# A change to a kernel

A Trainium2 kernel in Tile. Each change is traced through the code before it is run; then its result is given, and at the end why.

## The inputs

From the reference program:

~~~python
D_MODEL = 2048
BATCH = 1
SEQ = 256
DEPTH = 2
CHUNK = 64
Q_BLOCK = 128
MEM_LEN = 256
N_A_LAYERS = DEPTH // 2
N_B_LAYERS = DEPTH - N_A_LAYERS
MIX_WIDTH = D_MODEL
MEM_HEADS = 4
MEM_HEAD_DIM = D_MODEL // 16
MEM_WIDTH = MEM_HEADS * MEM_HEAD_DIM
TOK_WIDTH = MIX_WIDTH - MEM_WIDTH
LRU_WIDTH = TOK_WIDTH
LRU_BLOCKS = 12
LRU_BLOCK_DIM = LRU_WIDTH // LRU_BLOCKS
CONV_WIDTH = 4
LRU_C = 8.0
V_HEAD_DIM = 128
MLA_HEADS = TOK_WIDTH // V_HEAD_DIM
QK_NOPE_DIM = 128
QK_ROPE_DIM = 64
QK_HEAD_DIM = QK_NOPE_DIM + QK_ROPE_DIM
Q_LORA_RANK = 768
KV_LORA_RANK = 512
ROPE_THETA = 10000.0
A_IN_WIDTH = 2 * LRU_WIDTH + MEM_WIDTH
B_IN_WIDTH = Q_LORA_RANK + MEM_WIDTH
D_FF = 4 * D_MODEL
EPS = 1e-6
kernel_name = "yoco_rglru_mla_memory_trunk"
~~~

The reference program's inputs, by name, type and shape:

~~~text
x: float32 [1, 256, 2048]
mem: float32 [1, 256, 2048]
positions: int32 [1, 256]
g_mix_pre: float32 [2, 2048]
g_mix_post: float32 [2, 2048]
g_mlp_pre: float32 [2, 2048]
g_mlp_post: float32 [2, 2048]
g_mem: float32 [2, 2048]
w_mem_k: float32 [2, 2048, 512]
w_mem_v: float32 [2, 2048, 512]
w_o: float32 [2, 2048, 2048]
w_ff1: float32 [2, 2048, 8192]
w_ff2: float32 [2, 8192, 2048]
a_w_in: float32 [1, 2048, 3584]
a_conv_w: float32 [1, 4, 1536]
a_conv_b: float32 [1, 1536]
a_w_rgate: float32 [1, 12, 128, 128]
a_b_rgate: float32 [1, 1536]
a_w_igate: float32 [1, 12, 128, 128]
a_b_igate: float32 [1, 1536]
a_lambda: float32 [1, 1536]
b_w_in: float32 [1, 2048, 1280]
b_g_qa: float32 [1, 768]
b_w_qb: float32 [1, 768, 2304]
kv_g_in: float32 [2048]
kv_w_down: float32 [2048, 576]
kv_g_latent: float32 [512]
kv_w_up: float32 [512, 3072]
~~~

## The kernel

This version passes the check below. Parts that the changes do not touch are left out, as marked.

~~~python
import math
from collections import deque
from contextlib import ExitStack
import concourse.bass as bass
import concourse.tile as tile
from concourse import mybir
from concourse.masks import make_identity
from concourse._compat import with_exitstack
F32 = mybir.dt.float32
F32R = mybir.dt.float32r
I32 = mybir.dt.int32
AF = mybir.ActivationFunctionType
ALU = mybir.AluOpType
AX = mybir.AxisListType
P = 128
T = 256
NT = T // P
D = 2048
KD = D // P
EPS = 1e-6
LRU = 1536
NCH = LRU // P
# ... lines 23 to 26 left out
PARTS = [(0, 512), (512, 512), (1024, 512), (1536, 256), (1792, 256)]
# ... lines 28 to 30 left out
def split_const(x, pieces, bits):
    out = []
    for _ in range(pieces):
        m, e = math.frexp(x)
        top = math.ldexp(math.floor(math.ldexp(m, bits)), e - bits)
        out.append(top)
        x -= top
    out.append(x)
    return out
@with_exitstack
def trunk(ctx: ExitStack, tc: tile.TileContext, a: dict, out: bass.AP):
    nc = tc.nc
    cp = ctx.enter_context(tc.tile_pool(name="cp", bufs=1))
# ... lines 44 to 49 left out
    def enter(name, bufs=1):
        phase.close()
        return phase.enter_context(tc.tile_pool(name=name, bufs=bufs))
# ... lines 53 to 55 left out
    bg = deque()
    active = []
    def advance(e):
        want = next(e[0], 0)
        if want == 0:
            active.remove(e)
        else:
            e[1] = want
    def run(n):
        for e in [e for e in active if e[1] == n]:
# ... lines 66 to 68 left out
        if bg and bg[0] is None:
            if active:
                return
            bg.popleft()
        if bg:
            item = bg.popleft()
# ... lines 75 to 80 stand in the diff
            run(2)
    def aux():
        return ax.tile([P, 512], F32, name="aux", tag="aux")
    def small(n, name):
        return sp.tile([P, n], F32, name=name, tag=name, bufs=4)
    def sums(m, name):
        return sp.tile([P, NT, m], F32, name=name, tag=name, bufs=2)
    def scr(n, name):
        if n <= 256:
            return sp.tile([P, 256], F32, name=name, tag="s256", bufs=6)[:, :n]
        return sp.tile([P, 512], F32, name=name, tag="s512", bufs=5)[:, :n]
    def high(dst_hi, src, g=None):
        if g is None:
            nc.scalar.copy(out=dst_hi, in_=src)
        else:
            nc.scalar.activation(dst_hi, src, AF.Copy, scale=g)
    def low(dst_lo, dst_hi, src, g=None):
        if g is None:
            nc.vector.tensor_tensor(out=dst_lo, in0=src, in1=dst_hi.bitcast(F32), op=ALU.subtract)
        else:
            nc.vector.scalar_tensor_tensor(
                out=dst_lo, in0=src, scalar=g, in1=dst_hi.bitcast(F32), op0=ALU.mult, op1=ALU.subtract
            )
    class Gemm:
        def __init__(self, src, nk, n, kts=None, gain=None, single=0):
            self.src, self.nk, self.n, self.gain, self.groups, self.W = src, nk, n, gain, [], {}
            for kt in range(src.shape[0] // P) if kts is None else kts:
                last = self.groups[-1] if self.groups else None
                if last and len(last) < nk and last[-1] + 1 == kt and len(self.groups) > single:
                    last.append(kt)
                else:
                    self.groups.append([kt])
# ... lines 113 to 115 left out
    load_cap = 1 << 30
    def load():
        nonlocal n_loaded
        G, i = stream[n_loaded]
        ks, n = G.groups[i], G.n
        nk = len(ks)
        raw = wp.tile([P, 1024], F32, name="wraw", tag="wraw", bufs=RAW)[:, : nk * n]
        src = G.src[ks[0] * P : (ks[-1] + 1) * P, :].rearrange("(k p) n -> p k n", p=P)
        nc.sync.dma_start(out=raw.rearrange("p (k n) -> p k n", k=nk), in_=src)
        G.W[i] = raw
        n_loaded += 1
    def convert_high():
        nonlocal n_high
        G, i = stream[n_high]
        raw, ks, n = G.W[i], G.groups[i], G.n
        nk = len(ks)
        hi = wp.tile([P, 1024], F32R, name="whi", tag="whi", bufs=HELD)[:, : nk * n]
        if G.gain is None:
            high(hi, raw)
# ... lines 135 to 143 left out
        (raw, hi), ks, n = G.W[i], G.groups[i], G.n
# ... lines 145 to 163 left out
        return xp.tile([P, 4, 512], F32R, name="X", tag="X")
    def gemm(G, X, bcols=(), a=None, evac_b=None, evac_a=None, pre=None, after=None, halves=None):
# ... lines 166 to 171 left out
        def by_features(i):
            ks, hi, lo = G.W[i]
            for j, b in enumerate(bcols):
                for k, kt in enumerate(ks):
                    Xk = X[kt // 4][:, kt % 4, :]
                    first, last = (i, k) == (0, 0), (i, k) == (last_group, len(ks) - 1)
                    nc.tensor.matmul(psb[j], hi[:, k, b : b + P], Xk, start=first, stop=False)
                    nc.tensor.matmul(psb[j][:, 256:512], lo[:, k, b : b + P], Xk[:, 0:256], start=False, stop=last)
                if i == last_group:
                    evac_b(j, psb[j])
        def by_tokens(t, i):
            ks, hi, lo = G.W[i]
            for k, kt in enumerate(ks):
                Xk = X[kt // 4][:, kt % 4, :]
                xh, xl = Xk[:, t * P : (t + 1) * P], Xk[:, 256 + t * P : 256 + (t + 1) * P]
                first, last = (i, k) == (0, 0) and not (one_bank and t), (i, k) == (last_group, len(ks) - 1)
                kw = dict(skip_group_check=True) if one_bank else {}
                nc.tensor.matmul(psa[t], xh, a(hi[:, k, :]), start=first, stop=False, **kw)
                nc.tensor.matmul(psa[t], xh, a(lo[:, k, :]), start=False, stop=False, **kw)
                nc.tensor.matmul(psa[t], xl, a(hi[:, k, :]), start=False, stop=last, **kw)
                if last and not one_bank:
                    evac_a(t, psa[t])
                elif last and t:
                    for u in range(NT):
                        evac_a(u, psa[u])
        for i, ks in enumerate(groups):
# ... lines 198 to 200 left out
            if pre is not None:
                pre(ks[0])
            if a is not None and i == 0:
                na = a(G.W[0][1][:, 0, :]).free_size()
                one_bank = na <= 256 and halves is None
# ... lines 206 to 211 left out
            if a is not None:
                by_tokens(0, i)
                if halves is None:
                    by_tokens(1, i)
            if halves is None:
# ... lines 217 to 220 left out
        if halves is not None:
            for i in range(len(groups)):
                by_tokens(1, i)
                n_used += 1
                halves(i)
    def join(dst, ps, rows=None):
        c = sp.tile([P, T], F32, name="corr", tag="corr", bufs=4)
        nc.scalar.copy(out=c, in_=ps[:, 256:512])
        if rows is None:
            nc.vector.tensor_tensor(out=dst, in0=ps[:, 0:256], in1=c, op=ALU.add)
        else:
# ... lines 232 to 242 stand in the diff
        junk = sp.tile([P, 512], mybir.dt.bfloat16, name="junk", tag="junk", bufs=1)
        nc.scalar.activation(junk[:, :n], src, AF.Square, accum_out=dst)
    def rstd(dst, ss, n):
        m = dst.free_size()
        v = small(NT, "var")[:, :m]
        nc.vector.tensor_reduce(out=v, in_=ss, axis=AX.X, op=ALU.add)
        nc.vector.tensor_scalar(out=v, in0=v, scalar1=1.0 / n, scalar2=EPS, op0=ALU.mult, op1=ALU.add)
        nc.gpsimd.tensor_tensor(out=dst, in0=v, in1=neghalf[:, :m], op=ALU.pow)
    def turn(X, q, src, gain=None):
        kn = src[0].free_size() // P
        todo = []
        for k0 in range(0, kn, 2):
            ps = aux()
            for k in range(k0, k0 + 2):
                for t in range(NT):
                    c = (k - k0) * T + t * P
                    nc.tensor.transpose(ps[:, c : c + P], src[t][:, k * P : (k + 1) * P], ident)
            if gain is None:
                hi, lo = X[q][:, k0 : k0 + 2, 0:256], X[q][:, k0 : k0 + 2, 256:512]
                todo.append((hi, lo, ps.rearrange("p (k n) -> p k n", k=2), None))
                continue
            for k in range(k0, k0 + 2):
                c = (k - k0) * T
                todo.append((X[q][:, k, 0:256], X[q][:, k, 256:512], ps[:, c : c + T], gain(4 * q + k)))
        for hi, lo, ps, g in todo:
            high(hi, ps, g)
        yield 1
        for hi, lo, ps, g in todo:
            low(lo, hi, ps, g)
    def features(X, src, r, gain):
        n = src.shape[2]
        def one(q):
# ... lines 275 to 282 stand in the diff
    ident = cp.tile([P, P], F32, name="ident")
    make_identity(nc, ident)
    ones = cp.tile([P, P], F32, name="ones")
    nc.gpsimd.memset(ones, 1.0)
    neghalf = cp.tile([P, NT], F32, name="neghalf")
    nc.gpsimd.memset(neghalf, -0.5)
    def rows(srcs, n, name):
        st = scr(P, name + "_st")
# ... lines 291 to 297 stand in the diff
            nc.tensor.transpose(ps[:, :n], st[:n, :], ident[:n, :n])
            nc.vector.tensor_copy(out=pt, in_=ps[:, :n])
        return pt, finish
    by_layer = lambda name: a[name].rearrange("l (k p) -> (l k) p", p=P)
    pM, finish_M = rows([(32, by_layer("g_mem"))], 32, "pM")
    def other_rows():
        pB = rows([(32, by_layer("g_mix_pre")), (32, by_layer("g_mlp_pre")), (16, a["kv_g_in"].rearrange("(k p) -> k p", p=P))], 80, "pB")
        pA = rows(
            [(48, a["a_conv_w"].rearrange("l j (c p) -> (l j c) p", p=P))]
            + [(12, by_layer(name)) for name in ("a_conv_b", "a_b_rgate", "a_b_igate", "a_lambda")]
            + [(6, by_layer("b_g_qa")), (4, a["kv_g_latent"].rearrange("(c p) -> c p", p=P))],
            106, "pA",
        )
        return pB, pA
# ... lines 312 to 318 stand in the diff
        n_, z, u, s2, acc = (cp.tile([P, NCH], F32, name=f"sp{i}") for i in range(5))
        lam = pA[:, 84:96]
# ... lines 321 to 326 stand in the diff
        nc.vector.tensor_tensor(out=s2, in0=z, in1=z, op=ALU.mult)
        nc.vector.tensor_scalar(out=acc, in0=s2, scalar1=1.0 / 17, scalar2=1.0 / 15, op0=ALU.mult, op1=ALU.add)
# ... lines 329 to 338 stand in the diff
    rh_row = cp.tile([P, T], F32, name="rh_row")
    rh = [cp.tile([P, NT], F32, name=f"rh{i}") for i in range(2)]
    mkT = cp.tile([P, MH, T], F32, name="mkT")
    mv = cp.tile([P, NT, 512], F32, name="mv")
    qmT = cp.tile([P, MH, T], F32, name="qmT")
    mem_t = a["mem"].rearrange("b (t p) d -> p (b t) d", p=P)
    x_t = a["x"].rearrange("b (t p) d -> p (b t) d", p=P)
    out_t = out.rearrange("b (t p) d -> p (b t) d", p=P)
    def stats(dst, src):
        ss = sums(4, "ss")
        for t in range(NT):
            for q in range(4):
                sumsq(ss[:, t, q : q + 1], src[:, t, 512 * q : 512 * (q + 1)])
                if q % 2:
                    yield 1
        rstd(dst, ss, D)
    def mem_keys(l, X, **kw):
        def ev(j, ps):
            join(mkT[:, j, :], ps, rmem_row)
        gemm(K[l], X, bcols=(0, 128, 256, 384), evac_b=ev, **kw)
    def mem_values(l, X, **kw):
        def ev(t, ps):
            nc.scalar.activation(mv[:, t, :], ps, AF.Copy, scale=rmem[:, t : t + 1])
        gemm(V[l], X, a=lambda w: w, evac_a=ev, **kw)
    def softmax_rows(e, scores, parts, scale):
        n = len(parts)
        mx, sm, ri = small(n, "mx"), small(n, "sm"), small(n, "ri")
        for i, (lo, hi) in enumerate(parts):
            nc.vector.tensor_reduce(out=mx[:, i : i + 1], in_=scores[:, lo:hi], axis=AX.X, op=ALU.max)
        nc.vector.tensor_scalar(out=mx, in0=mx, scalar1=-scale, scalar2=None, op0=ALU.mult)
        yield 1
        for i, (lo, hi) in enumerate(parts):
            nc.scalar.activation(
                e[:, lo:hi], scores[:, lo:hi], AF.Exp, bias=mx[:, i : i + 1], scale=scale, accum_out=sm[:, i : i + 1]
# ... lines 373 to 377 left out
    def mem_head(hd, X):
        yield 2
        sc = aux()
# ... lines 381 to 384 left out
        e = scr(512, "e")
        yield from softmax_rows(e, sc, ((0, 256), (256, 512)), P**-0.5)
        yield 2
        pt = aux()
        for t in range(NT):
            for m in range(NT):
                nc.tensor.transpose(
                    pt[:, m * T + t * P : m * T + (t + 1) * P], e[:, t * T + m * P : t * T + (m + 1) * P], ident
                )
        ps = scr(512, "pt")
# ... lines 395 to 408 left out
    def mix_out(l, X, phase_name, halves=None, then=None):
        got = []
        ss = sums(len(PARTS), "ssp")
        firsts = iter(PARTS)
        def pre(kt):
            if kt == 8 and not got:
                if l == 1:
                    flush()
                yp = enter(phase_name)
                y = yp.tile([P, NT, D], F32, name="y", tag="y", bufs=1)
                got.extend((y, post_gain(a["g_mix_post"][l : l + 1, :], yp), yp))
        for q, (n0, n) in enumerate(PARTS):
            c = slice(n0, n0 + n)
            last = halves is not None and q == len(PARTS) - 1
            if q == 2 and then is not None:
                then()
            def ev(t, ps):
                y, g, _ = got
                sumsq(ss[:, t, q : q + 1], ps)
                def times_gain(q=q, c=c):
                    if q == 0:
                        yield 1
                    nc.vector.tensor_tensor(out=y[:, t, c], in0=ps, in1=g[:, c], op=ALU.mult)
                if q == 0:
                    bg.append(times_gain())
                else:
                    next(times_gain(), None)
                if last:
                    halves.evac(t, got[0], ss)
            gemm(WO[l][q], X, a=lambda w: w, evac_a=ev, pre=pre, halves=halves.after if last else None)
        return got[0], ss, got[2]
    def add(y, r, t, q):
        c = slice(512 * q, 512 * (q + 1))
        nc.vector.scalar_tensor_tensor(
            out=h[:, t, c], in0=y[:, t, c], scalar=r[:, t : t + 1], in1=h[:, t, c], op0=ALU.mult, op1=ALU.add
        )
    def residual(y, ss, gain, X):
        r = small(NT, "ry")
        def scale():
            rstd(r, ss, D)
            return
            yield
        def one(q):
            for t in range(NT):
                add(y, r, t, q)
            yield 2
            X.append(xtile())
            yield from turn(X, q, [h[:, t, 512 * q : 512 * (q + 1)] for t in range(NT)], gain)
        return [scale()] + [one(q) for q in range(4)]
    class Mixed:
        def __init__(self, gain, X):
            self.gain, self.X, self.r, self.ps = gain, X, small(NT, "ry"), {}
        def evac(self, t, y, ss):
            self.y = y
# ... lines 463 to 481 stand in the diff
                self.X.extend(xtile() for _ in range(4))
                convert_high()
                self.up(0, 0)
                self.up(0, 1)
                feed_low()
                self.up(0, 2)
                self.up(0, 3)
            elif i == 1:
                convert_high()
                self.turn(0, 0)
                self.high(0, 0)
            elif i == 2:
                convert_high()
# ... lines 495 to 507 stand in the diff
            self.turn(1, 1)
            self.high(1, 1)
            self.turn(0, 2)
            yield 1
            self.low(1, 1)
            self.up(1, 2)
            self.high(0, 2)
            yield 2
            self.turn(1, 2)
            self.high(1, 2)
            yield 1
            self.low(0, 2)
            self.low(1, 2)
            self.up(1, 3)
            yield 2
            self.turn(0, 3)
            self.high(0, 3)
            self.turn(1, 3)
            yield 1
            self.low(0, 3)
            self.high(1, 3)
            yield 1
            self.low(1, 3)
# ... lines 531 to 545 stand in the diff
                self.leave(0)
    def mlp(l, X, yp, halves=None, first=(), then=None):
        y = yp.tile([P, NT, D], F32, name="y", tag="y", bufs=1)
        g = post_gain(a["g_mlp_post"][l : l + 1, :], yp)
        ss = sums(len(PARTS), "ssp")
        ss4 = sums(4, "ss4")
        r2 = small(NT, "r2")
        rh = small(NT, "rhm")
# ... lines 554 to 561 stand in the diff
                F.append(xtile())
                def ev(j, ps, F=F[-1]):
                    s = scr(T, "fs")
                    join(s, ps)
                    def square():
                        nc.vector.scalar_tensor_tensor(out=s, in0=s, scalar=0.0, in1=s, op0=ALU.max, op1=ALU.mult)
                        nc.scalar.copy(out=F[:, j, 0:256], in_=s)
                        yield 1
                        nc.vector.tensor_tensor(
                            out=F[:, j, 256:512], in0=s, in1=F[:, j, 0:256].bitcast(F32), op=ALU.subtract
                        )
                    bg.append(square())
                gemm(UP[l][b][c], X, bcols=(0, 128, 256, 384), evac_b=ev)
            return F
        def down(b, F):
            final = b == NB - 1
            parts = PARTS if final and halves is None else BLOCKS
            sq = ss if parts is PARTS else ss4
            for q, (n0, n) in enumerate(parts):
                c = slice(n0, n0 + n)
                last = final and halves is not None and q == 3
                def ev(t, ps):
                    dst = y[:, t, c]
                    if b == 0:
                        nc.scalar.activation(dst, ps, AF.Copy, scale=r2[:, t : t + 1])
                    else:
                        nc.vector.scalar_tensor_tensor(
                            out=dst, in0=ps, scalar=r2[:, t : t + 1], in1=dst, op0=ALU.mult, op1=ALU.add
# ... lines 590 to 600 stand in the diff
        for b in range(NB):
            nxt = up(b + 1) if b + 1 < NB else None
            if nxt is None and then is not None:
                then()
            sq = down(b, F)
            F = nxt
        return y, sq
    mem_x = dp.tile([4, P, 4, 512], F32R, name="mem_x")
    def mem_again(X):
        for q in range(4):
            X.append(xtile())
            nc.gpsimd.dma_start(out=X[-1], in_=mem_x[q])
# ... lines 613 to 617 left out
    def plan_keys(l):
        K[l] = Gemm(a["w_mem_k"][l], 2, 512, gain=g_mem[l])
    def plan_values(l, **kw):
        V[l] = Gemm(a["w_mem_v"][l], 2, 512, gain=g_mem[l], **kw)
    def plan_out(l, kts):
        WO[l] = [Gemm(a["w_o"][l][:, n0 : n0 + n], 1024 // n, n, kts=kts) for n0, n in PARTS]
    def plan_mlp(l, narrow):
        w1, w2 = a["w_ff1"][l], a["w_ff2"][l]
        def up(b):
            UP[l][b] = [Gemm(w1[:, n0 : n0 + 512], 2, 512) for n0 in (b * 1024, b * 1024 + 512)]
        up(0)
        for b in range(NB):
            if b + 1 < NB:
                up(b + 1)
# ... lines 632 to 636 left out
    for g in range(3):
        WX.append(Gemm(wi[:, 512 * g : 512 * (g + 1)], 2, 512))
        WG.append(Gemm(wi[:, LRU + 512 * g : LRU + 512 * (g + 1)], 2, 512))
# ... lines 640 to 644 left out
    WC = [Gemm(wb[:, 384 * c : 384 * (c + 1)], 2, 384, gain=gain_of("mix1")) for c in range(2)]
    WL = [Gemm(a["kv_w_down"][:, 288 * c : 288 * (c + 1)], 3, 288, gain=gain_of("kv")) for c in range(2)]
    WQ.append(Gemm(wb[:, QR : QR + 512], 2, 512, gain=gain_of("mix1")))
    WQB, WKV = [], []
    for g in range(3):
        WQB.append(Gemm(a["b_w_qb"][0][:, 768 * g : 768 * (g + 1)], 1, 768))
# ... lines 651 to 662 stand in the diff
        XM.append(xtile())
        yield from turn(XM, q, chunks[q])
        nc.gpsimd.dma_start(out=mem_x[q], in_=XM[q])
# ... lines 666 to 707 stand in the diff
    convert_high()
# ... lines 709 to 722 stand in the diff
    late.update(mix1=g_mix[1], kv=g_kv)
    conv_w = lambda j, c: pA[:, 12 * j + c : 12 * j + c + 1]
    conv_b, b_r, b_i = col(pA, 48), col(pA, 60), col(pA, 72)
    g_qa, g_lat = col(pA, 96), col(pA, 102)
# ... lines 727 to 740 stand in the diff
        xi = lp.tile([P, 4, T], F32, name="xi", tag="xi", bufs=1)
        st = lp.tile([P, 4, T], F32, name="st", tag="st", bufs=1)
        av = lp.tile([P, 4, T], F32, name="av", tag="av", bufs=1)
        gw = lp.tile([P, 2, 4, P], F32, name="gw", tag="gw", bufs=1)
        nc.gpsimd.dma_start(out=gw[:, 0], in_=a["a_w_rgate"][0, 4 * g : 4 * g + 4].rearrange("c d e -> d c e"))
        nc.gpsimd.dma_start(out=gw[:, 1], in_=a["a_w_igate"][0, 4 * g : 4 * g + 4].rearrange("c d e -> d c e"))
        def ev_x(j, ps, g=g, th=th, xi=xi, av=av, gw=gw):
            c = 4 * g + j
            xb = lp.tile([P, T + 4], F32, name="xb", tag="xb", bufs=4)
            nc.vector.memset(xb[:, 0:4], 0.0)
            join(xb[:, 4:], ps)
            def conv():
                xc = lp.tile([P, T], F32, name="xc", tag="xc", bufs=3)
                nc.scalar.activation(xc, xb[:, 4:], AF.Identity, scale=conv_w(3, c), bias=conv_b(c))
                yield 1
                for w in (2, 1, 0):
                    nc.vector.scalar_tensor_tensor(
                        out=xc, in0=xb[:, w + 1 : w + 1 + T], scalar=conv_w(w, c), in1=xc, op0=ALU.mult, op1=ALU.add
                    )
                yield 2
                gp = aux()
# ... lines 762 to 781 stand in the diff
            def recur(j=j, th=th, xi=xi, st=st, av=av):
                nc.vector.scalar_tensor_tensor(
                    out=th[:, j, :], in0=av[:, j, :], scalar=1.0, in1=th[:, j, :], op0=ALU.add, op1=ALU.mult
                )
                nc.vector.scalar_tensor_tensor(
# ... lines 787 to 792 stand in the diff
                    out=xi[:, j, :], data0=th[:, j, :], data1=st[:, j, :], initial=0.0, op0=ALU.mult, op1=ALU.add
                )
            bg.append(recur())
        XO[g] = xo = []
        def ev_g(j, ps, xi=xi, xo=xo):
            ga = lp.tile([P, T], F32, name="ga", tag="ga", bufs=5)
            join(ga, ps)
            def gelu():
                if not xo:
                    xo.append(xtile())
                X = xo[0]
                w, s = scr(T, "gw_"), scr(T, "gs")
                c0 = math.sqrt(2.0 / math.pi)
                nc.scalar.activation(w, ga, AF.Square)
                yield 1
                nc.vector.scalar_tensor_tensor(
                    out=w, in0=w, scalar=1.0 / 0.044715, in1=ga, op0=ALU.add, op1=ALU.mult
                )
                nc.scalar.activation(s, w, AF.Tanh, scale=c0 * 0.044715)
# ... lines 812 to 818 stand in the diff
                nc.vector.tensor_tensor(out=X[:, j, 256:512], in0=w, in1=X[:, j, 0:256].bitcast(F32), op=ALU.subtract)
            bg.append(gelu())
        gemm(WG[g], XA, bcols=(0, 128, 256, 384), evac_b=ev_g)
    gemm(WQ[0], XA, bcols=(0, 128, 256, 384), evac_b=lambda j, ps: join(qmT[:, j, :], ps))
    flush()
    XO = [x[0] for x in XO[:3]] + [xtile()]
    for hd in range(0, MH, 2):
        bg.append((mem_head(hd, XO[3]), mem_head(hd + 1, XO[3])))
    cc = cp.tile([P, NT, 64], F32, name="cc")
    ss_ = cp.tile([P, NT, 64], F32, name="ss_")
    def rope_tables(pool):
        pos = pool.tile([P, NT], I32, name="pos")
        nc.gpsimd.dma_start(out=pos, in_=a["positions"].rearrange("b (t p) -> p (b t)", p=P))
        posf = pool.tile([P, NT], F32, name="posf")
        nc.vector.tensor_copy(out=posf, in_=pos)
        ang = pool.tile([P, NT, 32], F32, name="ang")
        for i in range(32):
            nc.gpsimd.memset(ang[:, :, i : i + 1], 10000.0 ** (-i / 32))
        err, m = (pool.tile([P, NT, 32], F32, name=n) for n in ("aerr", "am"))
        for t in range(NT):
            nc.vector.tensor_scalar_mul(ang[:, t, :], ang[:, t, :], posf[:, t : t + 1])
        nc.vector.memset(err, 0.0)
        def turns(period):
            nc.vector.tensor_scalar(out=m, in0=ang, scalar1=1.0 / period, scalar2=MAGIC, op0=ALU.mult, op1=ALU.add)
            nc.vector.tensor_scalar_add(m, m, -MAGIC)
        def take(dst, c):
            nc.vector.scalar_tensor_tensor(out=dst, in0=m, scalar=-c, in1=dst, op0=ALU.mult, op1=ALU.add)
        for k in (20, 10, 0):
            period = 2 * math.pi * 2.0**k
            c = split_const(period, 2, 12)
            turns(period)
# ... lines 850 to 855 stand in the diff
        for x in c:
# ... lines 857 to 867 stand in the diff
    y, ss, yp = mix_out(0, XO, "ya", then=lambda: mem_again(XM))
# ... lines 869 to 884 stand in the diff
    rq = cp.tile([P, NT], F32, name="rq")
    ssq = sums(2, "ssq")
    for c in range(2):
        def ev(t, ps):
            dst = cq[:, t, 384 * c : 384 * (c + 1)]
            nc.scalar.activation(dst, ps, AF.Copy, scale=rh[1][:, t : t + 1])
            sumsq(ssq[:, t, c : c + 1], dst)
# ... lines 892 to 897 stand in the diff
    for c in range(2):
        def ev(t, ps):
            nc.scalar.activation(ckv[:, t, 288 * c : 288 * (c + 1)], ps, AF.Copy, scale=rh[1][:, t : t + 1])
        gemm(WL[c], XB, a=lambda w: w, evac_a=ev)
    mask = cp.tile([P, 384], F32, name="mask")
# ... lines 903 to 905 left out
    def rope(dst, src, t, n):
        u, w = scr(256, "ru")[:, : n * 64], scr(256, "rw")[:, : n * 64]
        u, w = (x.rearrange("p (h c) -> p h c", c=64) for x in (u, w))
        c_, s_ = (x[:, t : t + 1, :].to_broadcast([P, n, 64]) for x in (cc, ss_))
        nc.vector.tensor_tensor(out=u, in0=src, in1=c_, op=ALU.mult)
        nc.vector.tensor_tensor(out=w, in0=src, in1=s_, op=ALU.mult)
        nc.vector.tensor_tensor(out=dst[:, :, 0:32], in0=u[:, :, 0:32], in1=w[:, :, 32:64], op=ALU.subtract)
        nc.vector.tensor_tensor(out=dst[:, :, 32:64], in0=u[:, :, 32:64], in1=w[:, :, 0:32], op=ALU.add)
    XL = []
    ssl = sums(1, "ssl")
# ... lines 916 to 921 stand in the diff
    kpT = cp.tile([P, 2, T], F32, name="kpT")
    def rope_key():
        for t in range(NT):
            rope(kpe[:, t, 0, 0:1, :], ckv[:, t : t + 1, KVR:], t, 1)
            nc.vector.tensor_copy(out=kpe[:, t, 1, 1, :], in_=kpe[:, t, 0, 0, :])
            yield 1 if t == 0 else 2
        ps = aux()
        for o in range(2):
            for t in range(NT):
                nc.tensor.transpose(
                    ps[:, o * T + t * P : o * T + (t + 1) * P], kpe[:, t, o].rearrange("p a c -> p (a c)"), ident
                )
        nc.vector.tensor_copy(out=kpT.rearrange("p a c -> p (a c)"), in_=ps)
    bg.append(rope_key())
    gemm(WQ[1], XB, bcols=(0, 128, 256, 384), evac_b=lambda j, ps: join(qmT[:, j, :], ps, rh_row))
    flush()
    XO = [None] * 4
    XO[3] = xtile()
    for hd in range(MH):
        bg.append(mem_head(hd, XO[3]))
    ap_ = enter("attn", 2)
    scale = 192**-0.5
    def head(j, X, qn, kn, v, qp):
        yield 2
        sc = aux()
        for lo, q, n in ((0, 0, P), (P, P, T)):
            dst = sc[:, lo : lo + n]
            nc.tensor.matmul(dst, qn[:, j, q : q + P], kn[:, j, 0:n], start=True, stop=False)
            nc.tensor.matmul(dst, qp[:, j // 2, q : q + P], kpT[:, j % 2, 0:n], start=False, stop=True)
        e = scr(512, "e")[:, 0:384]
        nc.vector.tensor_tensor(out=e, in0=sc[:, 0:384], in1=mask, op=ALU.add)
        yield 1
        yield from softmax_rows(e, e, ((0, P), (P, 384)), scale)
        yield 2
        pt = aux()
        for i in range(3):
            nc.tensor.transpose(pt[:, i * P : (i + 1) * P], e[:, i * P : (i + 1) * P], ident)
        ps = scr(512, "pt")[:, 0:384]
        nc.scalar.copy(out=ps, in_=pt[:, 0:384])
        yield 2
        o = aux()[:, 0:T]
        nc.tensor.matmul(o, v[:, 0, j * P : (j + 1) * P], ps[:, 0:T], start=True, stop=False)
        nc.tensor.matmul(o[:, P:T], v[:, 1, j * P : (j + 1) * P], ps[:, T:384], start=False, stop=True)
        high(X[:, j, 0:256], o)
        yield 1
        low(X[:, j, 256:512], X[:, j, 0:256], o)
    for g in range(3):
# ... lines 969 to 973 left out
        def ev_qa(t, ps, qr=qr):
# ... lines 975 to 980 left out
        def turn_q(qr=qr, qp=qp):
# ... lines 982 to 984 left out
            ps = aux()
            for i in range(2):
                for t in range(NT):
                    nc.tensor.transpose(
                        ps[:, i * T + t * P : i * T + (t + 1) * P],
                        qr[:, t, 2 * i : 2 * i + 2, :].rearrange("p a c -> p (a c)"), ident,
                    )
            nc.scalar.copy(out=qp.rearrange("p a c -> p (a c)"), in_=ps)
        bg.append(turn_q())
# ... lines 994 to 999 left out
                a=lambda w: w.rearrange("p (h c) -> p h c", c=256)[:, :, 128:256], evac_a=ev_v,
            )
        XO[g] = xtile()
        heads = [head(j, XO[g], qn, kn, v, qp) for j in range(4)]
        bg.extend(heads if g < 2 else [tuple(heads[:2]), tuple(heads[2:])])
# ... lines 1005 to 1011 stand in the diff
    "a_lambda", "b_w_in", "b_g_qa", "b_w_qb", "kv_g_in", "kv_w_down", "kv_g_latent", "kv_w_up",
]
def kernel(**inputs):
    import numpy as np
    import concourse.bacc as bacc
    from concourse.bass_utils import run_bass_kernel_spmd as run
# ... lines 1018 to 1023 left out
    out = nc.dram_tensor("out_0_dram", (1, T, D), F32, kind="ExternalOutput").ap()
# ... lines 1025 to 1028 left out
~~~

## The check

Each version is built for the chip and then run in the instruction-level simulator with its race detector on. The run must end, and the outputs must be finite and agree with the reference within bounds. A version can fail by a data race, a semaphore race, a deadlock, NaN or inf, wrong values, a read of memory that it has not written, or a refusal by the build. The simulator fills memory that was never written with NaN and refuses most reads of bytes that still belong to an earlier tile. Tile gives a tile its slot at its first write; tiles of one tag take their slots in the order in which the code first writes them, while other ready work may be reordered; a deadlock over slots is found when the kernel is built. The race detector takes semaphore waits and drains, with what follows from them, as order. Queue order serves between TensorE's matmuls and transposes, except in the row-tile case below; on another engine it does not order a compute instruction's write after an earlier compute instruction's read, whatever the distance. It also counts as data races, when nothing orders them, two engines on one PSUM bank and 32-partition quadrant, reads included; two matmuls from different row tiles of one tiling mode into one bank and quadrant; and two Pool instructions in which different Q7 cores both read or both write the same 16 partitions, the cores being counted from each operand's start partition. A wait on an engine's compute instruction covers its earlier compute instructions. Most reads of SBUF or PSUM bytes last written under another tensor's name are refused, padding included.

## Change 1, to the kernel above

~~~diff
--- before.py
+++ after.py
@@ -75,6 +75,9 @@
             for g in item if isinstance(item, tuple) else (item,):
                 active.append([g, 1])
                 advance(active[-1])
+    def wait():
+        return
+        yield
     def flush():
         while bg or active:
             run(1)
@@ -232,11 +235,13 @@
             nc.vector.tensor_tensor(out=c, in0=ps[:, 0:256], in1=c, op=ALU.add)
             nc.vector.tensor_tensor(out=dst, in0=c, in1=rows, op=ALU.mult)
     def as_row(dst, r):
+        diag = scr(T, "diag")
+        for t in range(NT):
+            nc.vector.tensor_scalar_mul(diag[:, t * P : (t + 1) * P], ident, r[:, t : t + 1])
+        yield 2
         ps = aux()
         for t in range(NT):
-            diag = scr(P, "diag")
-            nc.vector.tensor_scalar_mul(diag, ident, r[:, t : t + 1])
-            nc.tensor.matmul(ps[:, t * P : (t + 1) * P], ones, diag, start=True, stop=True)
+            nc.tensor.matmul(ps[:, t * P : (t + 1) * P], ones, diag[:, t * P : (t + 1) * P], start=True, stop=True)
         nc.vector.tensor_copy(out=dst, in_=ps[:, 0:T])
     def sumsq(dst, src):
         n = src.free_size()
@@ -275,8 +280,10 @@
             c = slice(512 * q, min(n, 512 * (q + 1)))
             hn = [scr(c.stop - c.start, "hn") for _ in range(NT)]
             for t in range(NT):
-                nc.vector.tensor_scalar_mul(hn[t], src[:, t, c], r[:, t : t + 1])
-            yield 2
+                (nc.vector if n < D else nc.gpsimd).tensor_scalar_mul(hn[t], src[:, t, c], r[:, t : t + 1])
+            yield 1 if n == D else 2
+            if n == D:
+                yield 2
             X.append(xtile())
             yield from turn(X, q, hn, gain)
         return [one(q) for q in range((n + 511) // 512)]
@@ -291,7 +298,7 @@
         pt = cp.tile([P, n], F32, name=name)
         r = 0
         for m, src in srcs:
-            nc.scalar.dma_start(out=st[r : r + m, :], in_=src)
+            nc.gpsimd.dma_start(out=st[r : r + m, :], in_=src)
             r += m
         def finish():
             ps = aux()
@@ -312,7 +319,8 @@
     def col(tile_, base):
         return lambda k: tile_[:, base + k : base + k + 1]
     g_mem = [col(pM, 0), col(pM, 16)]
-    mlam = cp.tile([P, NCH], F32, name="mlam")
+    mlam, hlam, nlam = (cp.tile([P, NCH], F32, name=n) for n in ("mlam", "hlam", "nlam"))
+    hb = cp.tile([P, 2 * NCH], F32, name="hb")
     def lru_rate(pA):
         base = cp.tile([P, NCH], F32, name="ebase")
         nc.gpsimd.memset(base, math.e)
@@ -321,6 +329,8 @@
         nc.vector.tensor_scalar(out=n_, in0=lam, scalar1=-1.0, scalar2=None, op0=ALU.mult)
         nc.vector.tensor_tensor(out=u, in0=lam, in1=n_, op=ALU.min)
         nc.gpsimd.tensor_tensor(out=z, in0=base, in1=u, op=ALU.pow)
+        yield 1
+        yield 1
         nc.vector.tensor_scalar_add(u, z, 2.0)
         nc.vector.reciprocal(out=u, in_=u)
         nc.vector.tensor_tensor(out=z, in0=z, in1=u, op=ALU.mult)
@@ -329,10 +339,15 @@
         for d in (13, 11, 9, 7, 5, 3, 1):
             nc.vector.tensor_tensor(out=acc, in0=acc, in1=s2, op=ALU.mult)
             nc.vector.tensor_scalar_add(acc, acc, 1.0 / d)
+            if d in (9, 3):
+                yield 1
         nc.vector.tensor_tensor(out=acc, in0=acc, in1=z, op=ALU.mult)
         nc.vector.tensor_scalar(out=n_, in0=n_, scalar1=0.0, scalar2=4.0, op0=ALU.max, op1=ALU.mult)
         nc.vector.tensor_scalar(out=acc, in0=acc, scalar1=8.0, scalar2=None, op0=ALU.mult)
         nc.vector.tensor_tensor(out=mlam, in0=acc, in1=n_, op=ALU.add)
+        nc.vector.tensor_scalar(out=hlam, in0=mlam, scalar1=0.5, scalar2=None, op0=ALU.mult)
+        nc.vector.tensor_scalar(out=nlam, in0=mlam, scalar1=-1.0, scalar2=None, op0=ALU.mult)
+        nc.vector.tensor_scalar(out=hb, in0=pA[:, 60:84], scalar1=0.5, scalar2=None, op0=ALU.mult)
     h = cp.tile([P, NT, D], F32, name="h")
     rmem = cp.tile([P, NT], F32, name="rmem")
     rmem_row = cp.tile([P, T], F32, name="rmem_row")
@@ -463,19 +478,21 @@
             rstd(self.r[:, t : t + 1], ss[:, t, :], D)
         def up(self, t, q):
             add(self.y, self.r, t, q)
-        def turn(self, t, q):
-            ps = self.ps[t, q] = aux()
+        def turn(self, t, q, halves=False):
+            ps = self.ps[t, q] = [aux()] * 4
             for k in range(4):
-                nc.tensor.transpose(ps[:, k * P : (k + 1) * P], h[:, t, 512 * q + k * P : 512 * q + (k + 1) * P], ident)
-        def high(self, t, q):
-            for k in range(4):
-                high(self.X[q][:, k, t * P : (t + 1) * P], self.ps[t, q][:, k * P : (k + 1) * P], self.gain(4 * q + k))
-        def low(self, t, q):
-            for k in range(4):
+                if halves and k == 2:
+                    ps[2:] = [aux()] * 2
+                nc.tensor.transpose(ps[k][:, k * P : (k + 1) * P], h[:, t, 512 * q + k * P : 512 * q + (k + 1) * P], ident)
+        def high(self, t, q, ks=range(4)):
+            for k in ks:
+                high(self.X[q][:, k, t * P : (t + 1) * P], self.ps[t, q][k][:, k * P : (k + 1) * P], self.gain(4 * q + k))
+        def low(self, t, q, ks=range(4)):
+            for k in ks:
                 c = slice(t * P, (t + 1) * P)
                 low(
                     self.X[q][:, k, 256 + t * P : 256 + (t + 1) * P], self.X[q][:, k, c],
-                    self.ps[t, q][:, k * P : (k + 1) * P], self.gain(4 * q + k),
+                    self.ps[t, q][k][:, k * P : (k + 1) * P], self.gain(4 * q + k),
                 )
         def after(self, i):
             if i == 0:
@@ -495,13 +512,15 @@
                 self.turn(0, 1)
                 self.low(0, 0)
             else:
+                self.up(1, 0)
+                self.turn(1, 0, True)
+                self.high(1, 0, (0, 1))
+                self.low(1, 0, (0, 1))
+                self.high(1, 0, (2, 3))
                 convert_low()
-                self.up(1, 0)
-                self.turn(1, 0)
-                self.high(1, 0)
+                self.low(1, 0, (2, 3))
+                self.high(0, 1)
                 self.up(1, 1)
-                self.low(1, 0)
-                self.high(0, 1)
         def rest(self):
             self.low(0, 1)
             yield 2
@@ -531,15 +550,18 @@
     class Ended:
         def __init__(self):
             self.r = small(NT, "ry")
-        def evac(self, t, y, ss):
-            self.y = y
+        def evac(self, t, y, ss, tail):
+            self.y, self.tail = y, tail
             rstd(self.r[:, t : t + 1], ss[:, t, :], D)
             if t == 1:
                 self.leave(1)
         def leave(self, t):
             for q in range(4):
-                add(self.y, self.r, t, q)
                 c = slice(512 * q, 512 * (q + 1))
+                src = self.y[:, t, c] if q < 3 else self.tail
+                nc.vector.scalar_tensor_tensor(
+                    out=h[:, t, c], in0=src, scalar=self.r[:, t : t + 1], in1=h[:, t, c], op0=ALU.mult, op1=ALU.add
+                )
                 (nc.sync if q % 2 == 0 else nc.scalar).dma_start(out=out_t[:, t, c], in_=h[:, t, c])
         def after(self, i):
             if i == 0:
@@ -554,8 +576,8 @@
         def scale():
             yield from stats(rh, h)
             nc.vector.tensor_tensor(out=r2, in0=rh, in1=rh, op=ALU.mult)
+        bg.append(scale())
         bg.extend(first)
-        bg.append(scale())
         def up(b):
             F = []
             for c in range(2):
@@ -590,11 +612,12 @@
                         )
                     if final:
                         sumsq(sq[:, t, q : q + 1], dst)
+                        to = scr(512, "yg") if last else dst
                         (nc.vector if n < 512 or last else nc.gpsimd).tensor_tensor(
-                            out=dst, in0=dst, in1=g[:, c], op=ALU.mult
+                            out=to, in0=dst, in1=g[:, c], op=ALU.mult
                         )
                     if last:
-                        halves.evac(t, y, sq)
+                        halves.evac(t, y, sq, to)
                 gemm(DOWN[l][b][q], F, a=lambda w: w, evac_a=ev, halves=halves.after if last else None)
             return sq
         F = up(0)
@@ -651,12 +674,12 @@
         WKV.append([Gemm(a["kv_w_up"][:, n0 : n0 + 512], 2, 512) for n0 in (1024 * g, 1024 * g + 512)])
     plan_out(1, [*range(12, 16), *range(12)])
     plan_mlp(1, False)
-    lp = enter("lru", 2)
+    mp = enter("mem")
     XM, XA = [], []
     ssm = sums(4, "ss")
     chunks = {}
     def fetch(q):
-        chunks[q] = [scr(512, "mtok") for _ in range(NT)]
+        chunks[q] = [mp.tile([P, 512], F32, name=f"mtok{q}{t}") for t in range(NT)]
         for t in range(NT):
             nc.sync.dma_start(out=chunks[q][t], in_=mem_t[:, t, 512 * q : 512 * (q + 1)])
     def mem_turn(q):
@@ -666,42 +689,50 @@
     def mem_sums(q):
         for t in range(NT):
             sumsq(ssm[:, t, q : q + 1], chunks[q][t])
+        return
+        yield
     def more(q):
         yield 2
         yield from mem_turn(q)
-        mem_sums(q)
-        if q == 1:
-            fetch(3)
-    def whole_mem():
+    def scale_mem():
         rstd(rmem, ssm, D)
-        yield 1
-        yield 2
-        as_row(rmem_row, rmem)
+        return
+        yield
     def x_load(i):
         t, c = i // 2, 1024 * (i % 2)
         nc.sync.dma_start(out=h[:, t, c : c + 1024], in_=x_t[:, t, c : c + 1024])
     def after(i):
-        nonlocal load_cap
-        load_cap = {0: 5, 1: 6, 2: 8, 3: 9, 4: 10, 5: 11, 6: 12}.get(i, 1 << 30)
-        if i == 1:
+        if i == 0:
+            bg.append(mem_sums(0))
+        elif i == 1:
             bg.append(more(2))
+        elif i == 2:
+            finish_B()
+            finish_A()
+            bg.append(mem_sums(1))
+            x_load(0)
         elif i == 3:
+            active.append([lru_rate(pA), 1])
             bg.append(more(3))
-            x_load(0)
+            x_load(1)
         elif i == 4:
-            x_load(1)
+            bg.append(mem_sums(2))
+            x_load(2)
         elif i == 5:
-            x_load(2)
-            bg.append(whole_mem())
+            bg.append(mem_sums(3))
+            x_load(3)
         elif i == 6:
-            x_load(3)
+            bg.append(scale_mem())
     fetch(0)
     load()
     load()
     load()
-    (pB, finish_B), (pA, finish_A) = other_rows()
     fetch(1)
     load()
+    load()
+    fetch(2)
+    fetch(3)
+    (pB, finish_B), (pA, finish_A) = other_rows()
     finish_M()
     for _ in mem_turn(0):
         pass
@@ -709,14 +740,8 @@
     convert_low()
     convert_high()
     convert_low()
-    mem_sums(0)
-    fetch(2)
-    load_cap = 4
     bg.append(more(1))
     mem_values(0, XM, after=after)
-    load_cap = 1 << 30
-    finish_B()
-    finish_A()
     g_mix = [col(pB, 0), col(pB, 16)]
     g_mlp = [col(pB, 32), col(pB, 48)]
     g_kv = col(pB, 64)
@@ -727,14 +752,10 @@
     bg.append(stats(rh[0], h))
     bg.append(None)
     bg.extend(features(XA, h, rh[0], g_mix[0]))
-    m2lam = cp.tile([P, NCH], F32, name="m2lam")
-    def rate():
-        lru_rate(pA)
-        nc.vector.tensor_scalar(out=m2lam, in0=mlam, scalar1=-2.0, scalar2=None, op0=ALU.mult)
-        return
-        yield
+    bg.append(as_row(rmem_row, rmem))
     mem_keys(0, XM)
-    bg.append(rate())
+    flush()
+    lp = enter("lru", 2)
     XO = [None] * 4
     for g in range(3):
         th = lp.tile([P, 4, T], F32, name="th", tag="th", bufs=1)
@@ -762,20 +783,24 @@
                 nc.tensor.matmul(gp[:, 0:T], gw[:, 0, j, :], xc, start=True, stop=True)
                 nc.tensor.matmul(gp[:, T : 2 * T], gw[:, 1, j, :], xc, start=True, stop=True)
                 ig = scr(T, "ig")
-                nc.scalar.activation(av[:, j, :], gp[:, 0:T], AF.Sigmoid, bias=b_r(c))
-                nc.scalar.activation(ig, gp[:, T : 2 * T], AF.Sigmoid, bias=b_i(c))
-                nc.scalar.activation(th[:, j, :], av[:, j, :], AF.Tanh, scale=mlam[:, c : c + 1])
+                nc.scalar.activation(av[:, j, :], gp[:, 0:T], AF.Tanh, bias=hb[:, c : c + 1], scale=0.5)
+                nc.scalar.activation(ig, gp[:, T : 2 * T], AF.Tanh, bias=hb[:, NCH + c : NCH + c + 1], scale=0.5)
+                nc.scalar.activation(
+                    th[:, j, :], av[:, j, :], AF.Tanh, scale=hlam[:, c : c + 1], bias=hlam[:, c : c + 1]
+                )
+                nc.scalar.activation(
+                    av[:, j, :], av[:, j, :], AF.Exp, scale=nlam[:, c : c + 1], bias=nlam[:, c : c + 1]
+                )
                 yield 1
-                nc.gpsimd.tensor_tensor(out=xi[:, j, :], in0=ig, in1=xc, op=ALU.mult)
+                nc.vector.scalar_tensor_tensor(
+                    out=xi[:, j, :], in0=ig, scalar=1.0, in1=xc, op0=ALU.add, op1=ALU.mult
+                )
             bg.append(conv())
         gemm(WX[g], XA, bcols=(0, 128, 256, 384), evac_b=ev_x)
         bg.append(None)
-        def root(g=g, st=st, th=th, av=av):
-            for j in range(4):
-                c = 4 * g + j
-                nc.scalar.activation(av[:, j, :], av[:, j, :], AF.Exp, scale=m2lam[:, c : c + 1])
+        def root(st=st, th=th):
+            nc.scalar.activation(st, th, AF.Sqrt)
             yield 1
-            nc.scalar.activation(st, th, AF.Sqrt)
         bg.append(root())
         bg.append(None)
         for j in range(4):
@@ -787,6 +812,7 @@
                     out=st[:, j, :], in0=av[:, j, :], scalar=1.0, in1=st[:, j, :], op0=ALU.add, op1=ALU.mult
                 )
                 nc.scalar.activation(th[:, j, :], th[:, j, :], AF.Copy, bias=1.0, scale=-1.0)
+                yield 1
                 nc.gpsimd.tensor_tensor(out=st[:, j, :], in0=st[:, j, :], in1=xi[:, j, :], op=ALU.mult)
                 yield 1
                 nc.vector.tensor_tensor_scan(
@@ -812,7 +838,7 @@
                 yield 1
                 nc.vector.scalar_tensor_tensor(out=s, in0=s, scalar=1.0, in1=ga, op0=ALU.add, op1=ALU.mult)
                 nc.vector.scalar_tensor_tensor(
-                    out=w, in0=s, scalar=0.5, in1=xi[:, j, :], op0=ALU.mult, op1=ALU.mult
+                    out=w, in0=s, scalar=0.25, in1=xi[:, j, :], op0=ALU.mult, op1=ALU.mult
                 )
                 nc.scalar.copy(out=X[:, j, 0:256], in_=w)
                 yield 1
@@ -850,6 +876,7 @@
             take(ang, c[0])
             take(ang, c[1])
             take(err, c[2])
+            yield 1
         nc.vector.tensor_tensor(out=ang, in0=ang, in1=err, op=ALU.add)
         c = split_const(2 * math.pi, 2, 12)
         turns(2 * math.pi)
@@ -857,11 +884,14 @@
             take(ang, x)
         lim = 3.1415925
         nc.vector.tensor_scalar(out=ang, in0=ang, scalar1=lim, scalar2=-lim, op0=ALU.min, op1=ALU.max)
+        yield 1
         for o in (0, 32):
             nc.scalar.activation(ss_[:, :, o : o + 32], ang, AF.Sin)
+        yield 1
         nc.vector.tensor_scalar(out=m, in0=ang, scalar1=-1.0, scalar2=None, op0=ALU.mult)
         nc.vector.tensor_tensor(out=ang, in0=ang, in1=m, op=ALU.max)
         nc.vector.tensor_scalar(out=ang, in0=ang, scalar1=-1.0, scalar2=math.pi / 2, op0=ALU.mult, op1=ALU.add)
+        yield 1
         for o in (0, 32):
             nc.scalar.activation(cc[:, :, o : o + 32], ang, AF.Sin)
     XM, XF = [], []
@@ -869,16 +899,15 @@
     bg.extend(residual(y, ss, g_mlp[0], XF))
     mem_keys(1, XM)
     flush()
-    rope_tables(yp)
     XM2, XB = [], []
-    y, ss = mlp(0, XF, yp, then=lambda: mem_again(XM2))
+    y, ss = mlp(0, XF, yp, first=[rope_tables(yp)], then=lambda: mem_again(XM2))
     bg.extend(residual(y, ss, None, XB))
     mem_values(1, XM2)
     flush()
     def whole():
         yield from stats(rh[1], h)
-        yield 2
-        as_row(rh_row, rh[1])
+        yield 1
+        yield from as_row(rh_row, rh[1])
     bg.append(whole())
     lat_ = enter("lat")
     cq = lat_.tile([P, NT, QR], F32, name="cq")
@@ -892,6 +921,7 @@
         gemm(WC[c], XB, a=lambda w: w, evac_a=ev)
     rstd(rq, ssq, QR)
     XC = []
+    bg.append(wait())
     bg.extend(features(XC, cq, rq, g_qa))
     ckv = lat_.tile([P, NT, KVR + 64], F32, name="ckv")
     rl = cp.tile([P, NT], F32, name="rl")
@@ -916,6 +946,7 @@
     for t in range(NT):
         sumsq(ssl[:, t, :], ckv[:, t, 0:KVR])
     rstd(rl, ssl, KVR)
+    bg.append(wait())
     bg.extend(features(XL, ckv[:, :, 0:KVR], rl, g_lat))
     kpe = lat_.tile([P, NT, 2, 2, 64], F32, name="kpe")
     nc.vector.memset(kpe, 0.0)
@@ -1005,7 +1036,8 @@
     XF = []
     mixed = Mixed(g_mlp[1], XF)
     y, ss, yp = mix_out(1, XO, "yb", mixed)
-    mlp(1, XF, yp, Ended(), first=[mixed.rest()])
+    bg.append(mixed.rest())
+    mlp(1, XF, yp, Ended())
 _INS = [
     "x", "mem", "positions", "g_mix_pre", "g_mix_post", "g_mlp_pre", "g_mlp_post", "g_mem", "w_mem_k", "w_mem_v",
     "w_o", "w_ff1", "w_ff2", "a_w_in", "a_conv_w", "a_conv_b", "a_w_rgate", "a_b_rgate", "a_w_igate", "a_b_igate",
~~~

### Trace

1. Hunks in order.
- `wait()` is an empty generator.
- `as_row` becomes a generator. One `diag` [P,256] (tag s256) is followed by `yield 2`, then matmuls into `aux`.
- `features` moves `hn` for n == D to GpSimd and adds a stage.
- `rows` DMAs go to the gpsimd queue.
- `hlam`, `nlam`, `hb` are new in `cp`. `lru_rate` becomes a generator.
- `Mixed.turn/high/low` can use two `aux` tiles for one (t, q).
- `Ended` takes a `tail`, a scr(512) tile (s512). In `mlp`, `scale` now precedes `first`.
- Pool `mem` holds eight [P,512] chunks. `after` has a new schedule. `as_row(rmem_row, rmem)` is queued before `mem_keys(0, XM)`. `flush()` and `enter("lru")` follow it.
- Gates use Tanh. `rope_tables` becomes a generator run inside `mlp`. Two `wait()` items are added. `mixed.rest()` moves to `bg`.

2. `wait`: `next(e[0], 0)` gives 0 and the entry is removed. It costs one pop and touches no memory.

3. LRU algebra. With u = tanh(x/2), sigmoid is (1+u)/2. Then `tanh(hlam*u + hlam)` equals tanh(mlam·sig), and `exp(nlam*u + nlam)` equals exp(-2·mlam·sig), as `m2lam` gave. `xi` is now (u+1)·xc, twice the earlier value. The scan is linear, and `scalar=0.25` replaces 0.5. `hb` comes from `pA[:, 60:84]`, covering columns 60..71 and 72..83, so `NCH + c` lands on b_i. The algebra is right.

4. Who writes `hlam`, `nlam`, `hb` first? `lru_rate` enters `active` at after(3), following `finish_A()` at after(2). Its four yields are drained at the latest by the `flush()` before `enter("lru")`. The first `conv` is created after that line.

5. `hn` slots. In `features`, one(q) writes two s512 tiles at its pop, reaches `yield 2` one run(1) later, and transposes in that cycle's run(2). One(2) therefore writes after one(0) has transposed: four tiles live against `bufs=5`. No slot cycle arises here.

6. `Mixed`. `turn(1, 0, True)` puts k=0,1 in one tile and k=2,3 in another. `high` and `low` index `self.ps[t, q][k]`, and both halves are read after their transposes. The first half's readers precede any use of the second, so it is released without needing the second. The `aux` buffer count is left out.

7. `Ended`. DOWN groups hold 1024 rows at n=512. evac(0) sets `tail`; after(0) calls `leave(0)` before the last group's evac(1) replaces it, provided there is more than one group. `to` is written by the multiply before `evac` receives it. Since `to` is separate from `dst`, the earlier in-place write over `sumsq`'s input disappears for that block.

8. Memory chunks. Eight tiles of 2 KiB per partition make 16 KiB, in a phase pool closed before `lru` opens. Each `sumsq` and turn follows its `fetch` in program order. `mem_sums` items and `more` items are appended one per `after(i)`, and `scale_mem` at i=6.

9. Does `rmem` exist for the mem_values evacuation? With one pop per group, more(1) goes at i=0, then mem_sums(0), more(2), mem_sums(1), more(3), mem_sums(2), mem_sums(3), and `scale_mem` at i=7. Whether run(1) precedes the evacuation within a group lies in omitted lines, as does the exact group count of V[0]. This stays open.

10. Does `rmem_row` exist when `mem_keys(0, XM)` reads it? Its evacuation is `join(mkT[:, j, :], ps, rmem_row)`, called when `i == last_group`. K[0] is `Gemm(..., 2, 512)` over 2048 rows with single=0, so it has 8 groups, i = 0..7.
 The queue entering it is stats, None, one(0), one(1), one(2), one(3), as_row.
 - c0: stats is popped and gives its first yield. `if q % 2: yield 1` gives four yields in all, at c0, c1, c2 and c3. The None at the head returns while stats is active.
 - c4: stats runs `rstd` and ends; None is popped and one(0) starts.
 - c5, c6, c7: one(1), one(2), one(3).
 - c8: as_row would be popped, and its copy into `rmem_row` would come in the run(2) after that.
 The gemm has only c0..c7.

11. Could the cycle rate be higher? `by_features` and `by_tokens` contain no `run`. The calls in the group loop are in omitted lines, so the rate is inferred. `after` queues one background item per group for seven groups in a row, and more(2) queued at i=1 feeds X[2] for i=5, both matching one run(1) and one run(2) per group. The earlier `whole_mem`, queued at i=5, finished `as_row` by the end of mem_values at that same rate; the new placement puts it behind four feature items and a barrier.

12. Consequence at that rate: the four joins are traced before `nc.vector.tensor_copy(out=dst, in_=ps[:, 0:T])` for `rmem_row`. It runs only in the new `flush()`, after the evacuation. Tile derives the dependence from traced order, so the read gets no producer. `rmem_row` is a `cp` tile with no other writer printed. The join multiplies by never-written bytes.

13. The rest. `rope_tables(yp)` runs inside layer 0's `mlp` and is drained by the later `flush()` before `cc` and `ss_` are used. In `whole`, `rh_row` is written well before WQ[1]: WC and WL come between. `mixed.rest()` finishes low(1,3) by c4, and X[3] is needed at i=6.

14. Weighing. The algebra, slots and pools close. The fault of steps 10 to 12 would occur on every schedule, since it is fixed by traced order, and it rests on one pop per group. If the omitted loop pops more often, `rmem_row` is written in time and the riskiest access closes. The forecast is a read of memory never written, met at the first memory-key join.

Verdict before the run: it reads memory that it has not written, or goes out of bounds (chance of passing: 40 in 100).

### Result

The version read memory that it had not written, or went out of bounds.

~~~text
RuntimeError: Attempt to read data for sbuf tensor rmem_row_95 (id: 17) accessed memory that's uninitialized
~~~

## Trying a fix

Steps 10 to 12 found this fault. The message's `rmem_row` is the vector that `join` reads in `mem_keys(0, XM)`; 95 and 17 only identify the tensor. A repair must trace `as_row` before that evacuation. Queueing it directly after `stats` uses a cycle in which the barrier waits anyway.

~~~diff
--- before.py
+++ after.py
@@ -751,7 +751,7 @@
     g_qa, g_lat = col(pA, 96), col(pA, 102)
     bg.append(stats(rh[0], h))
+    bg.append(as_row(rmem_row, rmem))
     bg.append(None)
     bg.extend(features(XA, h, rh[0], g_mix[0]))
-    bg.append(as_row(rmem_row, rmem))
     mem_keys(0, XM)
     flush()
~~~

At one pop per group, `as_row` starts at c1 and copies into `rmem_row` in that cycle's second stage, before the joins at c7. `scale_mem` is queued earlier, so `rmem` comes first. The barrier still waits for `stats` until c4, so the features keep their cycles. No tile is added. The risk left is a fault further on, in the gates, `rope_tables` or the last layer, which this stop hid. Chance of passing: 77 in 100.

The patched version passed the check.

The run confirms that the row is written before the first memory-key join and that nothing later fails the check; the patched version was not run on a chip. The patch cures the fault: the generator stays on the queue, overlapping `stats`, and only its place changes. It adds no wait and gives up no part of the change. The cycle numbers in the cause and forecast still rest on the left-out loop lines.

## Why change 1 failed

The deciding rule is the check's refusal of unwritten reads, applied to the code's queue order: Tile takes dependences from program order, so a read traced ahead of its only writer has no producer to wait for. In the original kernel `whole_mem`, which calls `as_row`, was queued during `mem_values`, ahead of `stats`, the barrier and the feature items; that version passed, so the row was written before the first join read it.

A chip would be harmed: the memory keys would be scaled by whatever bytes lay there (not run).

The trace in hindsight. The forecast was right, and steps 10 to 12 decided it.

Two false steps, both beside the fault. Step 6 says "The first half's readers precede any use of the second"; they precede only the second half's readers, since `turn(1, 0, True)` emits all four transposes, into both tiles, before `self.high(1, 0, (0, 1))`. The other is step 7's "DOWN groups hold 1024 rows at n=512". `wraw` is `[P, 1024]` and is cut to `nk * n`, so at n = 512 a group has at most two k-tiles, 256 rows.

Step 11's rate of one pop per group rested on left-out loop lines. The result fits it and rules out a rate fast enough to write `rmem_row` in time. Step 9's doubt about `rmem` also rested on left-out lines; the patched version, which keeps that schedule and passes, closes it for the simulator.

To carry over. When a direct call becomes a generator on a background queue, count the items and barriers ahead of it against the cycles before its first consumer is emitted. A later `flush()` cannot help a read already placed in program order.
